# A change to a kernel

A Trainium2 kernel in raw Bass. Each change is traced through the code before it is run; then its result is given, and at the end why.

## The inputs

From the reference program:

~~~python
D_MODEL = 1024
BATCH = 1
SEQ = 512
DEPTH = 2
GRID_W = 64
CTX_LEN = 256
EPS = 1e-6
NEG_INF = -1e30
MIX_WIDTH = D_MODEL
A_GROUPS = 4
A_CHUNK = 128
A_WIDTH = MIX_WIDTH // 2
A_GDIM = A_WIDTH // A_GROUPS
B_HEADS = 8
B_WIDTH = MIX_WIDTH - A_WIDTH
B_HDIM = B_WIDTH // B_HEADS
NA_ROWS = 8
NA_COLS = 16
NA_QCB = NA_COLS
NA_KCB = 2 * NA_COLS
C_HEADS = 16
C_KV_HEADS = 4
C_HDIM = D_MODEL // C_HEADS
C_QBLOCK = 128
ROPE_THETA = 10000.0
D_FF = 2816
CONV_W = 3
N_EVEN = (DEPTH + 1) // 2
N_ODD = DEPTH // 2
IN_AB = 2 * A_WIDTH + 3 * B_WIDTH
IN_C = (C_HEADS + 2 * C_KV_HEADS) * C_HDIM
HEAD_DIM = 64
MLA_HEADS = 6
MLA_NOPE = 64
MLA_ROPE = 32
MLA_V = 64
MLA_QK = MLA_NOPE + MLA_ROPE
Q_LORA = 256
KV_LORA = 128
SWA_HEADS = 6
SWA_KV_HEADS = 2
SWA_GROUP = SWA_HEADS // SWA_KV_HEADS
WINDOW = 128
SB_HEADS = 4
BLOCK = 128
NUM_BUCKETS = 32
MAX_DISTANCE = 128
MLA_WIDTH = MLA_HEADS * MLA_V
SWA_WIDTH = SWA_HEADS * HEAD_DIM
SB_WIDTH = SB_HEADS * HEAD_DIM
def setup_inputs(seed=0):
    out = dict(first_inputs(seed))
    for name, value in second_inputs(seed + 1).items():
        if name != "x":
            out[name + "_2"] = value
    return out
def setup_inputs(seed=0):
    import zlib
    import numpy as np
    out = dict(_drawn_inputs(seed))
    spreads = {}
    factors = {'a_b_s': 2.946,
     'a_v_g': 5.291,
     'b_rpb': 5.953,
     'c_q_g': 8.0,
     'c_k_g': 8.0,
     'conv_b': 5.393,
     'q_a_norm_2': 8.0,
     'mla_q_norm_2': 8.0,
     'mla_k_norm_2': 8.0,
     'swa_q_norm_2': 7.894,
     'swa_k_norm_2': 8.0,
     'sinks_2': 200.0,
     'rel_bias_2': 2.862}
    for name, (base, spread) in spreads.items():
        noise = np.random.default_rng([zlib.crc32(name.encode()), seed]).standard_normal(out[name].shape)
        drawn = base * np.exp(spread * noise) if base else spread * noise
        out[name] = __import__('jax').numpy.asarray(drawn.astype(out[name].dtype))
    for name, factor in factors.items():
        out[name] = (out[name] * factor).astype(out[name].dtype)
    return out
~~~

## The kernel

This version passes the check below. Parts that the changes do not touch are left out, as marked.

~~~python
from contextlib import ExitStack
import itertools
import numpy as np
import concourse.bass as bass
from concourse import mybir
F32 = mybir.dt.float32
F32R = mybir.dt.float32r
I32 = mybir.dt.int32
ALU = mybir.AluOpType
ACT = mybir.ActivationFunctionType
AX_X = mybir.AxisListType.X
P = 128
# ... lines 13 to 16 left out
T0 = TX + TC
# ... lines 18 to 33 left out
COLS = {}
NCOL = 0
for _n, _k in (("c", 16), ("norm_g", 64), ("norm_g_2", 48), ("b_ada", 96), ("b_mod", 144),
               ("a_v_g", 4), ("qg", 1), ("kg", 1), ("swq", 2), ("swk", 2), ("mq", 4), ("mk", 4), ("q_a", 4),
               ("kv_a", 2), ("out_norm", 16), ("conv", 2 * 44 * 4), ("freq", 1), ("least", 31)):
    COLS[_n] = NCOL
    NCOL += _k
def parts(T):
# ... lines 42 to 48 stand in the diff
    def __init__(self, K):
        self.K, self.sem = K, K.sem
        self.base, self.c_next = dict(K.total), len(K.chunks)
        counts = self.counts()
        self.ring_before = K.ring_now
        if not self.keeps_ring:
            K.ring_now = None
        if "out_ready" in counts:
            K.ring_now = self.ring_T
        for name, n in counts.items():
            K.total[name] = K.total.get(name, 0) + n
# ... lines 60 to 62 left out
    def at(self, name, n=0):
        return self.base.get(name, 0) + n
# ... lines 65 to 72 left out
    def slot(self, T, i, n=None):
# ... lines 74 to 99 left out
        K = self.K
# ... lines 101 to 109 left out
        K, c = self.K, self.c_next
# ... lines 111 to 120 left out
    def pool(self, e): pass
def add_chunk(K, src, a, b, used):
    K.chunks.append((src, a, b, used))
def up_chunk(K, w, col, used, n=P):
# ... lines 125 to 127 left out
def load_chunk(K, sp, c, n=0, src=None):
    if c < K.loaded or c >= len(K.chunks):
        return
    K.loaded = c + 1
# ... lines 132 to 137 left out
def split_hi(K, act, c, n=0):
# ... lines 139 to 145 left out
def split_lo(K, pool, c, n=0):
# ... lines 147 to 152 left out
def chunk_ops(K, pe, c, n=0):
# ... lines 154 to 165 left out
        K = self.K
# ... lines 167 to 170 left out
        K = self.K
# ... lines 172 to 184 left out
class SiluRows(Phase):
    def __init__(self, K, vectors):
        self.vectors = vectors
        super().__init__(K)
    def counts(self):
        return {"rows_in": 16 * len(self.vectors), "silu_ready": len(self.vectors)}
    def sp(self, e):
        K = self.K
        self.ahead(e)
        e.wait_ge(self.sem["bias_ready"], self.at("bias_ready"))
        for v, c in enumerate(self.vectors):
            e.dma_start(K.ada_acc[:, v, :], K.io["c_rows"][c:c + 1, :].to_broadcast([P, D])).then_inc(K.sem["rows_in"], 16)
    def act(self, e):
        K = self.K
# ... lines 199 to 209 left out
class Begun(Phase):
    def __init__(self, K, pos):
        self.pos = pos
        super().__init__(K)
    def counts(self):
        return {"const_in": 16 * len(self.K.consts), "rpb_in": 16, "table_in": 16}
    def loaded(self, e):
        e.wait_ge(self.K.sem["const_in"], 16 * len(self.K.consts))
    def sp(self, e):
        K = self.K
        self.ahead(e)
        e.dma_start(self.pos, K.io["pos"].to_broadcast([P, TX])).then_inc(K.sem["table_in"], 16)
# ... lines 222 to 225 left out
    def pool(self, e):
        for c in range(HL):
            split_lo(self.K, e, c)
    def dve(self, e):
# ... lines 230 to 232 left out
        ins.then_inc(self.K.sem["dve_step"], 1)
        e.wait_ge(self.K.sem["dve_step"], self.K.step())
        self.loaded(e)
        e.tensor_scalar(self.K.sinks, self.K.sinks, -1.0, None, ALU.mult).then_inc(self.K.sem["dve_step"], 1)
        e.wait_ge(self.K.sem["dve_step"], self.K.step())
        e.wait_ge(self.K.sem["table_in"], self.at("table_in", 16))
class Ada:
    def __init__(self, K, tasks):
        self.K, self.tasks, self.t0, self.rows = K, tasks, K.ada_tasks, K.rows
        K.ada_tasks += len(tasks)
    def place(self, c):
        K = self.K
        return K.ada_raw[:, c % 2, :], K.sem[f"ada_in{c % 2}"], 16 * (c // 2 + 1)
    def load(self, sp, i, q, n=0):
        K, t = self.K, self.t0 + i
# ... lines 248 to 255 left out
        K, t = self.K, self.t0 + i
# ... lines 257 to 269 left out
    def finish(self, dve, i, n=0):
        K, t = self.K, self.t0 + i
        dve.wait_ge(K.sem["ada_used"], 8 * (t + 1) + n * 16)
        b = COLS["b_ada"] + 8 * (t + EARLY)
        for v, dst in enumerate(self.tasks[i]):
# ... lines 275 to 277 left out
def newton(ph, e, total, r, tmp, T, i, n=1):
    K = ph.K
    e.scalar_tensor_tensor(out=tmp, in0=total, scalar=n * EPS, in1=r, op0=ALU.add, op1=ALU.mult).then_inc(ph.free(T, i), 1)
    e.wait_ge(ph.free(T, i), ph.is_read(T, i))
    e.scalar_tensor_tensor(out=tmp, in0=tmp, scalar=-0.5 / n, in1=r, op0=ALU.mult, op1=ALU.mult).then_inc(K.sem["dve_step"], 1)
    e.wait_ge(K.sem["dve_step"], K.step())
    e.scalar_tensor_tensor(out=r, in0=tmp, scalar=1.5, in1=r, op0=ALU.add, op1=ALU.mult).then_inc(K.sem["dve_step"], 1)
    e.wait_ge(K.sem["dve_step"], K.step())
class Modulated(Phase):
    def product(self, k):
        n = 2 if self.T == T0 else 3
        a = k % n * self.T
        return self.K.t2[:, :, :].rearrange("p a t -> p (a t)")[:, a:a + self.T]
    def factor(self):
        return self.K.rstd
    def gains(self, e, s):
        K = self.K
        g, _, scale = self.pre[s]
        e.scalar_tensor_tensor(
            out=K.coef[:, 16 * s + 8:16 * s + 16], in0=K.mod[:, scale:scale + 8],
            scalar=1.0, in1=K.cols[:, g:g + 8], op0=ALU.add, op1=ALU.mult).then_inc(K.sem["dve_step"], 1)
        e.wait_ge(K.sem["dve_step"], K.step())
    def high(self, e):
        K = self.K
        for k in range(8):
            e.wait_ge(self.sem["xm_full"], self.at("xm_full", k + 1))
            for s, (a, w) in enumerate(parts(self.T)):
# ... lines 305 to 308 left out
    def low(self, e):
        K, T = self.K, self.T
        for i in range(9):
            if i < 8:
# ... lines 313 to 315 left out
                for s, (a, w) in enumerate(parts(T)):
                    ins = e.scalar_tensor_tensor(out=self.product(i)[:, a:a + w], in0=K.h[:, i, a:a + w],
                                                 scalar=K.coef[:, 16 * s + 8 + i:16 * s + 9 + i],
                                                 in1=self.factor()[:, a:a + w], op0=ALU.mult, op1=ALU.mult)
                ins.then_inc(self.sem["xm_full"], 1)
            if i > 0:
                k = i - 1
                e.wait_ge(self.sem["xm_hi"], self.at("xm_hi", k + 1))
                for s, (a, w) in enumerate(parts(T)):
# ... lines 325 to 329 left out
class Norm(Modulated):
    def __init__(self, K, T, post, pre):
        self.T, self.post, self.pre = T, post, pre
        self.norm_y = post is not None and post[0][0] is not None
        self.sums = self.norm_y + (pre is not None)
        super().__init__(K)
        self.y_read = K.y_read if post is not None else None
    def counts(self):
        c = self.ring_counts(self.T, self.sums)
        c.update(sq_ready=8 * self.sums, sq_used=7 * self.sums, r0_ready=self.sums)
        if self.post is not None:
            c.update(h_ready=8)
        if self.pre is not None:
            c.update(xm_full=8, xm_hi=8, x_ready=8)
        return c
    def h_there(self, act, k):
        if self.post is not None:
            act.wait_ge(self.sem["h_ready"], self.at("h_ready", k + 1))
    def rstd_free(self, act):
        pass
    def squares(self, act, n, src, ready):
        K, T = self.K, self.T
        for k in range(8):
            ready(act, k)
            if k >= 2:
                act.wait_ge(self.sem["sq_used"], self.at("sq_used", 7 * n + k - 1))
            act.activation(K.t1[:, k % 2, 0:T], src[:, k, 0:T], ACT.Square).then_inc(self.sem["sq_ready"], 1)
# ... lines 357 to 359 left out
    def act(self, e):
        K, T = self.K, self.T
        if self.norm_y:
            self.squares(e, 0, K.y, self.y_read)
        if self.pre is not None:
            self.squares(e, self.sums - 1, K.h, self.h_there)
            self.high(e)
    def pe(self, e):
        K, T = self.K, self.T
        for n in range(self.sums):
            self.take(e, T, n)
            for k in range(8):
                e.wait_ge(self.sem["sq_ready"], self.at("sq_ready", 8 * n + k + 1))
                for a, w in parts(T):
                    ins = e.matmul(self.slot(T, n)[:, a:a + w], K.mean_d[:, :], K.t1[:, k % 2, a:a + w],
                                   start=(k == 0), stop=(k == 7))
                ins.then_inc(self.sem["sq_used" if k < 7 else "out_ready"], 1)
            if n == 0 and self.sums == 2:
                self.hold(e, 25 if T == T0 else 32, 5)
    def rsqrt(self, e, n):
        e.wait_ge(self.sem["r0_ready"], self.at("r0_ready", n + 1))
        newton(self, e, self.slot(self.T, n), self.K.rstd[:, 0:self.T], self.K.t2[:, 1, 0:self.T], self.T, n)
    def dve(self, e):
        K, T = self.K, self.T
        for s, _ in enumerate(parts(T)):
            if self.post is not None:
                g, gate, factor = self.post[s]
                dst = K.coef[:, 16 * s:16 * s + 8]
# ... lines 388 to 391 left out
                ins.then_inc(K.sem["dve_step"], 1)
                e.wait_ge(K.sem["dve_step"], K.step())
# ... lines 394 to 397 left out
        if self.post is not None:
            for k in range(8):
                src = K.y[:, k, 0:T]
                self.y_read(e, k)
                if self.norm_y:
                    e.tensor_tensor(K.t2[:, k % 2, 0:T], src, K.rstd[:, 0:T], ALU.mult).then_inc(K.sem["dve_step"], 1)
                    e.wait_ge(K.sem["dve_step"], K.step())
                    src = K.t2[:, k % 2, 0:T]
                for s, (a, w) in enumerate(parts(T)):
                    ins = e.scalar_tensor_tensor(out=K.h[:, k, a:a + w], in0=src[:, a:a + w],
                                                 scalar=K.coef[:, 16 * s + k:16 * s + k + 1],
                                                 in1=K.h[:, k, a:a + w], op0=ALU.mult, op1=ALU.add)
                ins.then_inc(self.sem["h_ready"], 1)
        if self.pre is not None:
            if self.post is not None:
                e.wait_ge(self.sem["h_ready"], self.at("h_ready", 8))
            self.rsqrt(e, self.sums - 1)
            self.low(e)
class FirstNorm(Norm):
    def __init__(self, K, T, pre, tasks):
        self.tasks = tasks
        super().__init__(K, T, None, pre)
    def counts(self):
        c = super().counts()
        c.update(first_used=8 * len(self.tasks), first_row=1, first_col=1)
        return c
    def sp(self, e):
        K, n = self.K, len(self.tasks)
# ... lines 426 to 435 left out
    def pe(self, e):
        K, n = self.K, len(self.tasks)
        super().pe(e)
# ... lines 439 to 453 left out
    def h_there(self, act, k):
        act.wait_ge(self.K.sem["x_in"], 32)
    def act(self, e):
        K, n = self.K, len(self.tasks)
        self.squares(e, 0, K.h, self.h_there)
# ... lines 459 to 466 left out
    def dve(self, e):
        K = self.K
# ... lines 469 to 471 left out
        for t, dst in enumerate(self.tasks):
# ... lines 473 to 477 left out
        ins.then_inc(K.sem["dve_step"], 1)
        e.wait_ge(K.sem["dve_step"], K.step())
# ... lines 480 to 482 left out
class Squares:
# ... lines 484 to 486 left out
    def kind_counts(self):
        return {self.kind + "_sq": 8, self.kind + "_used": self.adds, self.kind + "_total": 1,
                self.kind + "_seen": sum(k is not None for k in self.order[:-1])}
    def square(self, k):
        n, T = (2, self.T) if self.T == T0 else (3, self.T)
        return self.K.t1[:, :, :].rearrange("p a t -> p (a t)")[:, k % n * T:k % n * T + T]
    def squared(self, e, k):
        K, n = self.K, 2 if self.T == T0 else 3
# ... lines 495 to 516 left out
    def pool(self, e):
        for k in range(self.added, self.adds):
            self.add(e, k)
        for c in self.split_after:
            split_lo(self.K, e, c)
    def summed(self, e):
        e.wait_ge(self.sem["ada_read"], self.ada_read)
        e.wait_ge(self.sem["bias_ready"], self.at("bias_ready"))
        def product(x, first, last):
            for a, w in parts(self.T):
                ins = e.matmul(self.total()[:, a:a + w], self.K.mean_d[:, :], x[:, a:a + w], start=first, stop=last)
# ... lines 528 to 536 left out
            elif k is not None:
                ins.then_inc(self.sem[self.kind + "_seen"], 1)
    def first_root(self, e):
        K, T = self.K, self.T
        for k in range(self.done, 8):
            self.squared(e, k)
        e.wait_ge(self.sem[self.kind + "_total"], self.at(self.kind + "_total", 1))
        e.activation(K.rstd[:, 0:T], self.total(), ACT.Abs_reciprocal_sqrt, bias=K.eps[:, 0:1]).then_inc(self.sem["r0_ready"], 1)
# ... lines 545 to 550 stand in the diff
        self.act_lo, self.ada_read, self.tile_done, out.norm = self.at("act_lo"), K.ada_tasks, self.y_read, self
# ... lines 552 to 558 stand in the diff
    def factor(self):
        return self.total()
    def scaled(self, k):
        if self.T == T0:
            return self.slot(T0, 1 + k % 2)
        return self.K.pf[:, (2 + k % 3) * BANK:(3 + k % 3) * BANK]
    def product(self, k):
        return super().product(k) if self.T == T0 else self.scaled(k)
    def tile(self, k):
        return self.K.y[:, k, 0:self.T]
    def pe(self, e):
        K, T = self.K, self.T
# ... lines 571 to 573 left out
        for k in range(8):
            e.wait_ge(self.sem["sq_ready"], self.at("sq_ready", k + 1))
            for a, w in parts(T):
                ins = e.matmul(self.slot(T, 0)[:, a:a + w], K.mean_d[:, :], K.t1[:, k % 2, a:a + w],
                               start=(k == 0), stop=(k == 7))
            ins.then_inc(self.sem["sq_used" if k < 7 else "out_ready"], 1)
    def act(self, e):
        K, T = self.K, self.T
        self.first_root(e)
# ... lines 583 to 589 stand in the diff
        r, tmp = K.rstd[:, 0:self.T], self.total()
        e.scalar_tensor_tensor(out=tmp, in0=total, scalar=EPS, in1=r, op0=ALU.add, op1=ALU.mult).then_inc(
            self.free(self.T, 0) if n else K.sem["dve_step"], 1)
        if n:
            e.wait_ge(self.free(self.T, 0), self.is_read(self.T, 0))
        else:
            e.wait_ge(K.sem["dve_step"], K.step())
        e.scalar_tensor_tensor(out=tmp, in0=tmp, scalar=-0.5, in1=r, op0=ALU.mult, op1=ALU.mult).then_inc(K.sem["dve_step"], 1)
        e.wait_ge(K.sem["dve_step"], K.step())
        e.scalar_tensor_tensor(out=tmp, in0=tmp, scalar=1.5, in1=r, op0=ALU.add, op1=ALU.mult).then_inc(K.sem["dve_step"], 1)
        e.wait_ge(K.sem["dve_step"], K.step())
    def dve(self, e):
        K, T = self.K, self.T
        for s, _ in enumerate(parts(T)):
            g, gate, _ = self.post[s]
            e.tensor_tensor(K.coef[:, 16 * s:16 * s + 8], K.mod[:, gate:gate + 8], K.cols[:, g:g + 8], ALU.mult).then_inc(K.sem["dve_step"], 1)
            e.wait_ge(K.sem["dve_step"], K.step())
# ... lines 607 to 613 stand in the diff
                ins = e.scalar_tensor_tensor(out=K.h[:, k, a:a + w], in0=t[:, a:a + w],
# ... lines 615 to 621 stand in the diff
    def __init__(self, K, pre):
        self.T, self.pre, out = TX, [pre], K.phases[-1]
        self.begin("sq", 7 if isinstance(out, Proj) else 6)
        super().__init__(K)
        self.tile_done, self.ada_read, self.act_lo = K.h_done, K.ada_tasks, self.at("act_lo")
        out.norm = self
    def counts(self):
        return dict(r0_ready=1, xm_full=8, xm_hi=8, x_ready=8, **self.kind_counts())
    def total(self):
        return self.K.pf[:, 6 * BANK:7 * BANK]
# ... lines 632 to 642 left out
    def dve(self, e):
        K = self.K
# ... lines 645 to 647 left out
        e.scalar_tensor_tensor(out=tmp, in0=self.total(), scalar=EPS, in1=r, op0=ALU.add, op1=ALU.mult).then_inc(K.sem["dve_step"], 1)
        e.wait_ge(K.sem["dve_step"], K.step())
        e.scalar_tensor_tensor(out=tmp, in0=tmp, scalar=-0.5, in1=r, op0=ALU.mult, op1=ALU.mult).then_inc(K.sem["dve_step"], 1)
        e.wait_ge(K.sem["dve_step"], K.step())
        e.scalar_tensor_tensor(out=tmp, in0=tmp, scalar=1.5, in1=r, op0=ALU.add, op1=ALU.mult).then_inc(K.sem["dve_step"], 1)
        e.wait_ge(K.sem["dve_step"], K.step())
        self.low(e)
class Gate:
    def __init__(self, gate, factor):
        self.gate, self.factor = gate, factor
    def begin(self, K, e):
        e.tensor_scalar(K.coef[:, 0:8], K.mod[:, self.gate:self.gate + 8], self.factor, None,
                        ALU.mult).then_inc(K.sem["dve_step"], 1)
        e.wait_ge(K.sem["dve_step"], K.step())
    def add(self, K, e, m, product):
        return e.scalar_tensor_tensor(out=K.h[:, m, 0:TX], in0=product, scalar=K.coef[:, m:m + 1],
                                      in1=K.h[:, m, 0:TX], op0=ALU.mult, op1=ALU.add)
class Proj(Phase):
    def __init__(self, K, T, w, jobs, x_wait=None, tasks=(), gate=None):
        self.lead = None
        self.T, self.x_wait, self.gate, self.norm, self.pool_first, self.table = T, x_wait, gate, None, None, None
# ... lines 669 to 677 left out
        super().__init__(K)
        self.ada = Ada(K, list(tasks))
        self.c0 = len(K.chunks)
        for i, ((col, n, tok, _), t, own) in enumerate(self.products):
            if t:
                continue
# ... lines 684 to 701 left out
        K, T = self.K, self.T
# ... lines 703 to 726 left out
        K = self.K
# ... lines 728 to 736 left out
    def pe(self, e):
        K, T = self.K, self.T
# ... lines 739 to 747 left out
        for k in range(8) if ws else ():
            self.x_wait(e, k)
            for i, (wh, wl) in enumerate(ws):
                n = self.products[i][0][1]
                for a, w in parts(T):
# ... lines 753 to 761 left out
        for i, ((_, n, _, _), tok, own) in list(enumerate(self.products))[pair:]:
            if i >= early:
                self.take(e, T, i)
            if tok is None:
                wh, wl = chunk_ops(K, e, own[0])
                for k in range(8):
                    if i == 0 and self.x_wait:
                        self.x_wait(e, k)
                    for a, w in parts(T):
# ... lines 771 to 789 left out
    def act(self, e):
        T = self.T
        if self.table:
            self.table.after(e, -1)
        for i, ((_, n, _, read), tok, own) in enumerate(self.products):
            if tok is None:
                if self.gate:
                    self.next_weights(e, i)
                    self.norm.squared(e, i - 1)
                    continue
# ... lines 800 to 827 left out
    def pool(self, e):
        for i in range(self.n):
            if self.pool_first and i == self.n // 2:
                self.pool_first(e)
            if self.norm:
                self.norm.add(e, i - 1)
                if i == 7:
                    continue
            split_lo(self.K, e, self.c0 + i + HL)
class Ffn(Phase):
    def __init__(self, K, T, w_up, w_down, a_col, g_col, conv, tasks, gate=None):
        self.gate, self.norm = gate, None
        self.T, self.w_up, self.w_down, self.a_col, self.g_col, self.conv = T, w_up, w_down, a_col, g_col, conv
        super().__init__(K)
# ... lines 842 to 852 left out
        K.y_read = K.h_done = lambda e, k: e.wait_ge(self.free(T, self.down_tile(GRP, k)), self.is_read(T, self.down_tile(GRP, k)))
    def counts(self):
        c = self.ring_counts(self.T, 12 * GRP)
        c.update(tap=4 * GRP if self.conv is not None else 0, gate=2 * GRP, prod=2 * GRP, act_hi=2 * GRP,
# ... lines 857 to 896 left out
        K = self.K
# ... lines 898 to 928 left out
    def pe(self, e):
        K, T = self.K, self.T
        def body(e, j, n):
            if j < GRP:
                if j == 0:
# ... lines 934 to 939 left out
                    for k in range(8):
                        e.wait_ge(self.sem["x_ready"], self.at("x_ready", k - 7))
                        for q, (wh, wl) in enumerate(ws):
                            for a, w in parts(T):
# ... lines 944 to 947 left out
                for q in range(4) if j > 0 else (2, 3):
# ... lines 949 to 951 left out
                    for k in range(8):
                        for a, w in parts(T):
# ... lines 954 to 977 left out
    def act(self, e):
        K, T = self.K, self.T
        def body(e, j, n):
            for i in range(2) if j < GRP else ():
# ... lines 982 to 994 left out
                if self.conv is not None:
                    e.wait_ge(self.free(T, t), self.is_read(T, t) + self.free_n(n))
                    e.activation(K.t2[:, i, 0:T], K.t2[:, i, 0:T], ACT.Silu).then_inc(self.sem["gate"], 1)
# ... lines 998 to 1008 left out
    def dve(self, e):
        K, T = self.K, self.T
        def body(e, j, n):
            ada = self.ada if self.has_ada(j) else None
            for i in range(2) if j < GRP else ():
                for q in (2 * i, 2 * i + 1):
# ... lines 1015 to 1029 left out
                    elif q % 2:
                        e.wait_ge(self.sem["gate"], self.at("gate", 2 * j + i + 1 + n * 4))
                        e.tensor_tensor(K.t1[:, i, 0:T], self.slot(T, t - 1), K.t2[:, i, 0:T], ALU.mult).then_inc(self.sem["prod"], 1)
# ... lines 1033 to 1059 left out
        ins.then_inc(self.K.sem["dve_step"], 1)
        e.wait_ge(self.K.sem["dve_step"], self.steps0 + 4 * j + q + 1 + n * 8)
    def pool(self, e):
        K, T = self.K, self.T
        def body(e, j, n):
            for i in range(2) if j < GRP else ():
                for q in (2 * i, 2 * i + 1):
                    split_lo(K, e, self.up_chunk_of(j, q) + HL, n)
                if self.conv is not None:
                    e.wait_ge(self.sem["gate"], self.at("gate", 2 * j + i + 1 + n * 4))
                    e.tensor_tensor(K.t1[:, i, 0:T], K.t1[:, i, 0:T], K.t2[:, i, 0:T], ALU.mult).then_inc(self.sem["prod"], 1)
                e.wait_ge(self.sem["act_hi"], self.at("act_hi", 2 * j + i + 1 + n * 4))
                e.tensor_tensor(K.alo[:, j % 2, i, 0:T], K.t1[:, i, 0:T],
                                         K.ahi[:, j % 2, i, 0:T].bitcast(F32), ALU.subtract).then_inc(self.sem["act_lo"], 1)
            if j > 0 and not (j == GRP and self.norm):
                for q in range(2):
                    split_lo(K, e, self.down_chunk_of(j, q) + HL, n)
        self.run(e, body)
# ... lines 1078 to 1081 left out
        K = self.K
# ... lines 1083 to 1086 left out
        ins.then_inc(K.sem["dve_step"], 1)
        e.wait_ge(K.sem["dve_step"], K.step())
# ... lines 1089 to 1092 left out
        e.reciprocal(K.bag[:, :, 1], K.bag[:, :, 1]).then_inc(K.sem["dve_step"], 1)
        e.wait_ge(K.sem["dve_step"], K.step())
# ... lines 1095 to 1099 left out
        K = self.K
# ... lines 1101 to 1108 left out
        c.update(ya_done=4)
        return c
    def dve(self, e):
        K = self.K
# ... lines 1113 to 1126 left out
        K = self.K
# ... lines 1128 to 1136 left out
    def __init__(self, K, srcs, T, ready, first=0):
        self.srcs, self.T, self.first, self.ready = srcs, T, first, ready
# ... lines 1139 to 1142 left out
        K, T = self.K, self.T
# ... lines 1144 to 1148 left out
        K, T = self.K, self.T
# ... lines 1150 to 1160 left out
class Attn(Phase):
    def __init__(self, K, groups, bias=None, keep=None):
# ... lines 1163 to 1221 left out
        K, bias = self.K, self.bias
# ... lines 1223 to 1242 left out
    def pool(self, e):
        bias = self.bias
        for i in range(4 if self.keep else 0, bias.n if bias else 0):
            if i == bias.free:
                self.settled(e)
            if i >= 4 and bias.raws < 4:
                e.wait_ge(self.sem["nm_ready"], self.at("nm_ready", self.used(i // 2 - 2)))
            self.prepare(e, i)
        if self.split:
            self.split.low(e)
# ... lines 1253 to 1257 left out
        K, n = self.K, len(self.steps)
# ... lines 1259 to 1369 left out
    def dve(self, e):
        K, n = self.K, len(self.steps)
# ... lines 1372 to 1384 left out
                    e.tensor_reduce(m, x[:, w:], AX_X, ALU.min).then_inc(K.sem["dve_step"], 1)
                    e.wait_ge(K.sem["dve_step"], K.step())
# ... lines 1387 to 1394 left out
                e.tensor_tensor(d, d, K.causal[:, :], ALU.add).then_inc(K.sem["dve_step"], 1)
                e.wait_ge(K.sem["dve_step"], K.step())
            e.tensor_reduce(nm, x, AX_X, ALU.max, negate=True).then_inc(self.sem["nm_ready"], 1)
        def normal(s, j):
            total, r = self.stat(1, s, j), self.stat(2, s, j)
            e.wait_ge(self.sem["p_exp"], self.at("p_exp", self.ub[s] + j + 1))
            if self.group(s).sinks:
                e.tensor_tensor(total, total, self.stat(3, s, j), ALU.add).then_inc(K.sem["dve_step"], 1)
                e.wait_ge(K.sem["dve_step"], K.step())
            e.reciprocal(r, total).then_inc(K.sem["dve_step"], 1)
            e.wait_ge(K.sem["dve_step"], K.step())
            e.tensor_scalar(self.p(s, j), self.p(s, j), r, None, ALU.mult).then_inc(self.sem["p_ready"], 1)
        def normal_both(s):
            c = [6 * kind + 2 * (s % self.ns) for kind in range(4)]
            total, r, sink = (K.stat[:, c[k]:c[k] + 2] for k in (1, 2, 3))
            e.wait_ge(self.sem["p_exp"], self.at("p_exp", self.ub[s + 1]))
            if self.group(s).sinks:
                e.tensor_tensor(total, total, sink, ALU.add).then_inc(K.sem["dve_step"], 1)
                e.wait_ge(K.sem["dve_step"], K.step())
            e.reciprocal(r, total).then_inc(K.sem["dve_step"], 1)
            e.wait_ge(K.sem["dve_step"], K.step())
# ... lines 1416 to 1436 left out
class HeadNorm(Phase):
    def __init__(self, K, T, tiles, start=None, chunks=()):
        self.T, self.tiles, self.start = T, tiles, start
# ... lines 1440 to 1454 left out
        c.update(sq_ready=n, r0_ready=n, qn_ready=n, qc_ready=sum(t["rope"] is not None for t in self.tiles))
# ... lines 1456 to 1459 left out
    def pe(self, e):
        K, T = self.K, self.T
        for i, (kind, j) in enumerate(self.order):
# ... lines 1463 to 1480 left out
            elif kind == "sum":
                e.wait_ge(self.sem["sq_ready"], self.at("sq_ready", j + 1))
# ... lines 1483 to 1493 left out
        K, T = self.K, self.T
# ... lines 1495 to 1506 left out
    def act(self, e):
        K, T = self.K, self.T
        self.settled(e)
        e.wait_ge(self.sem["out_ready"], self.at("out_ready"))
        def tile(j):
# ... lines 1512 to 1517 left out
            e.activation(K.t1[0:t["dst"].shape[0], j % 2, 0:T], t["dst"], ACT.Square).then_inc(self.sem["sq_ready"], 1)
        def guess(j):
            i, t = self.place["sum", j], self.tiles[j]
# ... lines 1521 to 1531 left out
    def dve(self, e):
        K, T = self.K, self.T
        e.wait_ge(self.sem["cs_ready"], self.at("cs_ready"))
        def norm(j):
            i, t = self.place["sum", j], self.tiles[j]
# ... lines 1537 to 1541 left out
        def rotate(j):
# ... lines 1543 to 1550 left out
            e.wait_ge(K.sem["dve_step"], K.step())
            e.wait_ge(self.sem["qc_ready"], self.at("qc_ready", j + 1))
            e.tensor_tensor(t["dst"][:, 0:TX], K.t2[0:f, j % 2, 0:TX], src, ALU.add).then_inc(self.free(T, i), 1)
# ... lines 1554 to 1558 left out
    def pool(self, e):
        K = self.K
        e.wait_ge(self.sem["cs_ready"], self.at("cs_ready"))
        for j in range(len(self.tiles) + 1):
            if j < len(self.tiles) and self.chunks:
                split_lo(K, e, self.c0 + j + HL)
            if j < len(self.tiles) and self.tiles[j]["rope"]:
                t = self.tiles[j]
                e.wait_ge(self.sem["qn_ready"], self.at("qn_ready", j + 1))
                if j >= 2:
                    e.wait_ge(self.free(self.T, self.place["rot", j - 2]), self.is_read(self.T, self.place["rot", j - 2]))
                e.tensor_tensor(K.t2[0:t["dst"].shape[0], j % 2, 0:TX], t["dst"][:, 0:TX], t["rope"][1], ALU.mult).then_inc(self.sem["qc_ready"], 1)
class GroupNorm(Phase):
# ... lines 1572 to 1578 left out
        return dict(gn_sq=3, gn_col=2, r0_ready=2, gn_ready=2)
    def square(self, i):
        return self.K.t1[:, :, :].rearrange("p a t -> p (a t)")[:, i * TX:i * TX + TX]
    def squared(self, e, i):
        if i < 3:
            e.wait_ge(*self.read[i])
            e.activation(self.square(i), self.tiles[i], ACT.Square).then_inc(self.sem["gn_sq"], 1)
    def total(self, g):
        return self.K.pf[:, (6 + g) * BANK:(7 + g) * BANK]
    def guess(self, g):
        return self.K.t2[:, :, :].rearrange("p a t -> p (a t)")[:, g * TX:g * TX + TX]
    def sums(self, e):
        e.wait_ge(self.sem["bias_ready"], self.at("bias_ready"))
        for i, g in enumerate((0, 0, 1)):
            e.wait_ge(self.sem["gn_sq"], self.at("gn_sq", i + 1))
            ins = e.matmul(self.total(g), self.K.ones[:, :], self.square(i), start=(i != 1), stop=(i > 0))
            if i > 0:
                ins.then_inc(self.sem["gn_col"], 1)
    def act(self, e):
        for g, (_, _, n) in enumerate(self.groups):
            e.wait_ge(self.sem["gn_col"], self.at("gn_col", g + 1))
# ... lines 1600 to 1602 left out
        K = self.K
# ... lines 1604 to 1606 left out
            e.scalar_tensor_tensor(out=x, in0=x, scalar=n * EPS, in1=r, op0=ALU.add, op1=ALU.mult).then_inc(K.sem["dve_step"], 1)
            e.wait_ge(K.sem["dve_step"], K.step())
            e.scalar_tensor_tensor(out=x, in0=x, scalar=-0.5 / n, in1=r, op0=ALU.mult, op1=ALU.mult).then_inc(K.sem["dve_step"], 1)
            e.wait_ge(K.sem["dve_step"], K.step())
            e.scalar_tensor_tensor(out=x, in0=x, scalar=1.5, in1=r, op0=ALU.add, op1=ALU.mult).then_inc(K.sem["dve_step"], 1)
# ... lines 1612 to 1662 left out
class BiasTable(Phase):
# ... lines 1664 to 1677 left out
    def signs(self, e, first, end):
        K = self.K
        for b in range(first, end):
            if b == 0:
                e.wait_ge(self.sem["rel_ready"], self.at("rel_ready", 1))
            if b >= 2:
                e.wait_ge(self.sem["sign_used"], self.at("sign_used", b - 1))
            c = COLS["least"] + b
            e.activation(self.sign(b), K.t2[:, 0, 0:TX], ACT.Sign, bias=K.cols[:, c:c + 1]).then_inc(self.sem["sign_ready"], 1)
    def distances(self, e):
# ... lines 1688 to 1710 left out
        e.tensor_tensor(rel, rel, own, ALU.add).then_inc(self.sem["rel_ready"], 1)
        e.wait_ge(self.sem["rel_ready"], self.at("rel_ready", 1))
# ... lines 1713 to 1716 left out
    def dve(self, e):
# ... lines 1718 to 1721 left out
        for b in range(31):
            e.wait_ge(self.sem["sign_ready"], self.at("sign_ready", b + 1))
# ... lines 1724 to 1726 left out
            ins.then_inc(self.sem["sign_used"], 1)
            e.wait_ge(self.sem["sign_used"], self.at("sign_used", b + 1))
# ... lines 1729 to 1745 left out
class Stick(Phase):
# ... lines 1747 to 1770 left out
    def pe(self, e):
# ... lines 1772 to 1776 left out
        e.wait_ge(self.sem["table_in"], self.at("table_in"))
# ... lines 1778 to 1875 left out
class MixNorm(Phase):
# ... lines 1877 to 1887 left out
    def total(self):
        return self.K.pf[:, 7 * BANK:8 * BANK]
    def square(self, e, g):
        for i in self.span(g):
            e.activation(self.squares[i], self.tiles[i], ACT.Square).then_inc(self.sem["mix_sq"], 1)
    def sums(self, e, g):
        if g > 0:
            e.wait_ge(self.sem["mix_read"], self.at("mix_read", g))
        span = self.span(g)
        for i in span:
            e.wait_ge(self.sem["mix_sq"], self.at("mix_sq", i + 1))
            ins = e.matmul(self.total(), self.K.ones[:, :], self.squares[i], start=(i == span[0]), stop=(i == span[-1]))
        ins.then_inc(self.sem["mix_total"], 1)
    def root(self, e, g):
        e.wait_ge(self.sem["mix_total"], self.at("mix_total", g + 1))
        e.activation(self.roots[g], self.total(), ACT.Abs_reciprocal_sqrt, bias=self.K.eps[:, 0:1],
                     scale=1.0 / self.groups[g][2]).then_inc(self.sem["mix_r0"], 1)
    def apply(self, e, g):
        K, n, r = self.K, self.groups[g][2], self.roots[g]
        tmp = self.squares[self.span(g)[-1]]
        e.wait_ge(self.sem["mix_r0"], self.at("mix_r0", g + 1))
        e.scalar_tensor_tensor(out=tmp, in0=self.total(), scalar=n * EPS, in1=r, op0=ALU.add, op1=ALU.mult).then_inc(self.sem["mix_read"], 1)
        e.wait_ge(self.sem["mix_read"], self.at("mix_read", g + 1))
# ... lines 1911 to 1914 left out
        for i in self.span(g):
            e.scalar_tensor_tensor(out=self.tiles[i], in0=self.tiles[i], scalar=self.gains[i], in1=r, op0=ALU.mult,
                                   op1=ALU.mult).then_inc(self.sem["mix_done"], 1)
    def high(self, e):
        for i in range(5):
            e.wait_ge(self.sem["mix_done"], self.at("mix_done", i + 1))
            e.activation(self.K.xhi[:, self.first[i], 0:TX], self.tiles[i], ACT.Copy).then_inc(self.sem["begun_hi"], 1)
    def low(self, e):
        for i in range(5):
            k = self.first[i]
            e.wait_ge(self.sem["begun_hi"], self.at("begun_hi", i + 1))
            e.tensor_tensor(self.K.xlo[:, k, 0:TX], self.tiles[i], self.K.xhi[:, k, 0:TX].bitcast(F32),
                            ALU.subtract).then_inc(self.sem["begun_lo"], 1)
    def ready(self, e):
        e.wait_ge(self.sem["begun_lo"], self.at("begun_lo", 5))
class LastNorm(Phase):
# ... lines 1931 to 1935 left out
    def total(self):
        return self.K.pf[:, 6 * BANK:7 * BANK]
    def square(self, i):
        return self.K.t1[:, :, :].rearrange("p a t -> p (a t)")[:, i * TX:i * TX + TX]
    def sums(self, e):
        for i in range(3):
            e.wait_ge(self.sem["sq_ready"], self.at("sq_ready", i + 1))
            e.matmul(self.total(), self.K.ones[:, :], self.square(i), start=(i == 0), stop=(i == 2)).then_inc(self.sem["sq_used"], 1)
    def act(self, e):
        K = self.K
        e.wait_ge(self.sem["o_done"], self.at("o_done"))
        for i in range(3):
            e.activation(self.square(i), self.tiles[i], ACT.Square).then_inc(self.sem["sq_ready"], 1)
        e.wait_ge(self.sem["sq_used"], self.at("sq_used", 3))
# ... lines 1950 to 1954 left out
    def dve(self, e):
        K, r, tmp = self.K, self.K.rstd[:, 0:TX], self.K.t2[:, 0, 0:TX]
        e.wait_ge(self.sem["r0_ready"], self.at("r0_ready", 1))
        e.scalar_tensor_tensor(out=tmp, in0=self.total(), scalar=384 * EPS, in1=r, op0=ALU.add, op1=ALU.mult).then_inc(K.sem["dve_step"], 1)
# ... lines 1959 to 1965 left out
    def pool(self, e):
        K = self.K
        for i in range(3):
            e.wait_ge(self.sem["mix_hi"], self.at("mix_hi", i + 1))
            e.tensor_tensor(K.xlo[:, i, 0:TX], self.tiles[i], K.xhi[:, i, 0:TX].bitcast(F32),
                            ALU.subtract).then_inc(self.sem["mix_lo"], 1)
class MlaNorm(Phase):
# ... lines 1973 to 1998 left out
    def pe(self, e):
        K = self.K
        def add(j):
            e.wait_ge(self.sem["sq_ready"], self.at("sq_ready", j + 1))
# ... lines 2003 to 2008 left out
            ins.then_inc(self.sem["sq_used"], 1)
# ... lines 2010 to 2034 left out
        e.wait_ge(self.sem["mix_read"], self.mix.at("mix_read", 2))
# ... lines 2036 to 2046 left out
    def act(self, e):
# ... lines 2048 to 2051 left out
        e.activation(self.square(0), self.raw_pe, ACT.Square).then_inc(self.sem["sq_ready"], 1)
        for j, x in enumerate(self.tiles):
            i = self.order.index(x)
            e.wait_ge(self.sem["out_ready"], self.at("out_ready", i + 1))
            if j >= 2:
                e.wait_ge(self.sem["sq_used"], self.at("sq_used", j - 1))
            e.activation(self.square(j + 1), self.slot(TX, i), ACT.Square).then_inc(self.sem["sq_ready"], 1)
# ... lines 2059 to 2062 left out
        e.wait_ge(self.sem["sq_used"], self.at("sq_used", 9))
# ... lines 2064 to 2066 left out
    def dve(self, e):
# ... lines 2068 to 2077 left out
        for j, (kind, g) in enumerate(self.tiles):
            i = self.order.index((kind, g))
            e.wait_ge(self.sem["sq_ready"], self.at("sq_ready", j + 2))
# ... lines 2081 to 2088 left out
        total, r, tmp = self.sums(), K.rstd[0:96, 0:TX], self.tmp
        e.scalar_tensor_tensor(out=tmp, in0=total, scalar=96 * EPS, in1=r, op0=ALU.add, op1=ALU.mult).then_inc(K.sem["dve_step"], 1)
# ... lines 2091 to 2103 left out
    def pool(self, e):
        K = self.K
        e.wait_ge(self.sem["cs_ready"], self.at("cs_ready"))
        for i in range(3):
            if i == 0:
                e.wait_ge(self.sem["pe_gained"], self.at("pe_gained", 1))
            else:
                e.wait_ge(self.free(TX, i - 1), self.is_read(TX, i - 1))
            src = self.rot_src(i)
            e.tensor_tensor(self.like(src, self.turned(i)), src, self.like(src, K.cosT), ALU.mult).then_inc(self.sem["qc_ready"], 1)
        self.mix.low(e)
# ... lines 2115 to 2156 left out
def build(nc, io, out, stop=None):
# ... lines 2158 to 2162 left out
    with ExitStack() as ctx:
# ... lines 2164 to 2316 left out
        def tile1(dst, gain, rope, n=64, sums=None):
            return dict(dst=dst, gain=K.cols[0:dst.shape[0], gain:gain + 1], rope=rope, n=n,
                        sum=K.ones64[:, :] if sums is None else sums,
# ... lines 2320 to 2440 left out
class Load(Phase):
# ... lines 2442 to 2446 left out
    def sp(self, e):
        self.ahead(e)
        self.drained(e)
        e.wait_ge(self.sem["h_ready"], self.at("h_ready"))
        e.wait_ge(self.K.sem["ada_read"], self.tasks)
        for dst, src in self.what:
            e.dma_start(dst, src).then_inc(self.K.sem["table_in"], 16)
    def dve(self, e):
        e.wait_ge(self.sem["table_in"], self.at("table_in", 16 * len(self.what)))
    def pool(self, e):
        if self.pool_reads:
            e.wait_ge(self.sem["table_in"], self.at("table_in", 16 * len(self.what)))
# ... lines 2459 to 2492 left out
def lay_out(a):
# ... lines 2494 to 2505 left out
    def heads_in(w, order, first, axis):
        index = np.arange(w.shape[axis])
# ... lines 2508 to 2596 left out
~~~

## The check

Each version is built for the chip and then run in the instruction-level simulator with its race detector on. The run must end, and the outputs must be finite and agree with the reference within bounds. A version can fail by a data race, a semaphore race, a deadlock, NaN or inf, wrong values, a read of memory that it has not written, or a refusal by the build. The simulator fills memory that was never written with NaN and refuses most reads of bytes that still belong to an earlier tile.

## Change 1, to the kernel above

~~~diff
--- before.py
+++ after.py
@@ -42,7 +42,7 @@
     return [(0, TX)] if T == TX else [(0, TX), (TX, TC)]
 EXTRA_SEMS = ["pe_gained", "mla_r", "qn_ready", "qc_ready", "gn_ready", "ang_ready", "cs_ready", "bias_ready", "bias_kept", "z_ready",
               "st_abs", "st_e", "st_nl", "a_ready", "lg_ready", "st_exp", "so_ready", "st_done", "mw_in", "rpb_in",
-              "st_used", "table_in", "y_sq", "y_used", "y_total", "sq_total", "y_seen", "sq_seen", "sq_sq", "gn_sq", "gn_col", "mix_sq", "mix_total", "mix_r0", "mix_read", "mix_done", "begun_hi", "begun_lo", "rel_ready", "sign_ready", "sign_used"]
+              "st_used", "table_in", "y_sq", "y_used", "y_total", "sq_total", "y_seen", "sq_seen", "sq_sq", "gn_sq", "gn_col", "term_ready", "h_added", "mix_sq", "mix_total", "mix_r0", "mix_read", "mix_done", "begun_hi", "begun_lo", "rel_ready", "sign_ready", "sign_used"]
 AREA = 4 * 4 * T0 + 3072
 class Phase:
     keeps_ring = False
@@ -545,6 +545,7 @@
         for c in self.split_after:
             split_hi(K, e, c)
 class InnerNorm(Squares, Norm):
+    SHARED = (1, 3, 5)
     def __init__(self, K, T, post, pre, out):
         self.begin("y", 7 if isinstance(out, Proj) else 5 if T == T0 else 6)
         super().__init__(K, T, post, pre)
@@ -552,7 +553,7 @@
     def counts(self):
         c = super().counts()
         c.update(self.ring_counts(self.T, 1))
-        c.update(sq_ready=8, sq_used=7, **self.kind_counts())
+        c.update(sq_ready=8, sq_used=7, h_ready=5, term_ready=3, h_added=3, **self.kind_counts())
         return c
     def total(self):
         return self.K.pf[:, 6 * BANK:6 * BANK + self.T]
@@ -583,7 +584,22 @@
         self.squares(e, 0, K.h, self.h_there)
         self.high(e)
     def rstd_free(self, act):
-        act.wait_ge(self.sem["h_ready"], self.at("h_ready", 8))
+        act.wait_ge(self.sem["h_ready"], self.at("h_ready", 5))
+    def h_there(self, e, k):
+        shared = sum(x < k for x in self.SHARED)
+        if k in self.SHARED:
+            e.wait_ge(self.sem["h_added"], self.at("h_added", shared + 1))
+        else:
+            e.wait_ge(self.sem["h_ready"], self.at("h_ready", k - shared + 1))
+    def term(self, i):
+        n = 2 if self.T == T0 else 3
+        return self.K.t2[:, :, :].rearrange("p a t -> p (a t)")[:, i % n * self.T:i % n * self.T + self.T]
+    def pool(self, e):
+        super().pool(e)
+        for i, k in enumerate(self.SHARED):
+            h = self.K.h[:, k, 0:self.T]
+            e.wait_ge(self.sem["term_ready"], self.at("term_ready", i + 1))
+            e.tensor_tensor(h, h, self.term(i), ALU.add).then_inc(self.sem["h_added"], 1)
     def root(self, e, n, total):
         K = self.K
         e.wait_ge(self.sem["r0_ready"], self.at("r0_ready", n + 1))
@@ -607,7 +623,17 @@
             self.gains(e, s)
         self.root(e, 0, self.total())
         for k in range(8):
-            t = self.scaled(k)
+            if k in self.SHARED:
+                i = self.SHARED.index(k)
+                if i >= 2 and T == T0:
+                    e.wait_ge(self.sem["h_added"], self.at("h_added", i - 1))
+                for s, (a, w) in enumerate(parts(T)):
+                    ins = e.scalar_tensor_tensor(out=self.term(i)[:, a:a + w], in0=K.y[:, k, a:a + w],
+                                                 scalar=K.coef[:, 16 * s + k:16 * s + k + 1],
+                                                 in1=self.total()[:, a:a + w], op0=ALU.mult, op1=ALU.mult)
+                ins.then_inc(self.sem["term_ready"], 1)
+                continue
+            t = self.scaled(k - sum(x < k for x in self.SHARED))
             e.tensor_tensor(t, K.y[:, k, 0:T], self.total(), ALU.mult).then_inc(K.sem["dve_step"], 1)
             e.wait_ge(K.sem["dve_step"], K.step())
             for s, (a, w) in enumerate(parts(T)):
@@ -615,7 +641,7 @@
                                              scalar=K.coef[:, 16 * s + k:16 * s + k + 1],
                                              in1=K.h[:, k, a:a + w], op0=ALU.mult, op1=ALU.add)
             ins.then_inc(self.sem["h_ready"], 1)
-        e.wait_ge(self.sem["h_ready"], self.at("h_ready", 8))
+        e.wait_ge(self.sem["h_ready"], self.at("h_ready", 5))
         self.root(e, 1, self.slot(T, 0))
         self.low(e)
 class PreNorm(Squares, Modulated):
~~~

### Trace

**Step 1. The diff, hunk by hunk.**
- `EXTRA_SEMS`: adds the names `term_ready` and `h_added`.
- `InnerNorm.SHARED = (1, 3, 5)`: a class constant.
- `counts`: `h_ready` becomes 5, `term_ready` 3 and `h_added` 3.
- `rstd_free`: its target moves from 8 to 5. `h_there` is overridden. `term` names a piece of `K.t2`. A new `pool` adds `term` into `K.h[:, k]`.
- `dve`: for k in 1, 3, 5 one `scalar_tensor_tensor` writes `term(i)`. The others use `scaled` with a compacted index.
- `dve` end: the wait on `h_ready` moves from 8 to 5.

**Step 2. Do the counts match the increments?** Tiles 0, 2, 4, 6, 7 reach `ins.then_inc(self.sem["h_ready"], 1)`, which is 5. Tiles 1, 3, 5 reach `continue` after `term_ready`, which is 3, and Pool increments `h_added` 3 times. `super().counts()` carries `h_ready=8` from `Norm`, and the later `c.update(... h_ready=5 ...)` replaces it. Phase bases come from `K.total`, which sums these counts, so a later `at("h_ready")` such as the one in `Load` follows the new total. Each skipped `dve_step` increment goes with a skipped `K.step()`. Everything balances.

**Step 3. `h_there` by hand.**
- k=0: shared 0, `h_ready` 1.
- k=1: `h_added` 1.
- k=2: shared 1, `h_ready` 2, the second DVE increment.
- k=3: `h_added` 2. k=4: `h_ready` 3. k=5: `h_added` 3.
- k=6: shared 3, `h_ready` 4. k=7: `h_ready` 5.

Each target names the increment of that very tile. Only DVE increments `h_ready` and `term_ready`, and only Pool increments `h_added`, so no printed wait can be met by a different producer.

**Step 4. Size and slots of `term`.** TX is 512 and TC 256 by the inputs, so T0 is 768. `product` already slices the flattened `K.t2` in two pieces of T0 or three of TX. 2*768 = 3*512 = 1536 elements, so `term` stays inside under the same layout.
- T0: i=0 uses elements 0..767, i=1 uses 768..1535, i=2 uses 0..767 again.
- TX: the three pieces are distinct.

Could DVE overwrite term 0 while Pool reads it? At i=2 with T0 the line `e.wait_ge(self.sem["h_added"], self.at("h_added", i - 1))` waits for 1, the completion of Pool's first add. That closes the reuse.

**Step 5. Earlier users of `K.t2`.** `Ffn` has ACT and Pool touching `K.t2`, so does the first term write meet them? DVE first passes `root(e, 0, ...)`, which waits for `r0_ready` 1. ACT raises that in `first_root` after waiting for `y_total`, which PE raises after the square sums. Those sums need Pool's adds and ACT's squares. Earlier work on all three engines therefore lies behind that wait. A table kept in `K.t2` across a TX norm would sit in lines left out; none of the printed lines shows one.

**Step 6. Pool's order and data.** Pool runs `super().pool(e)`, which is `Squares.pool`: the adds, then `split_lo`. Its adds come before the total that DVE needs. `split_lo` follows ACT's `split_hi`, which ACT already executes before its squares of `K.h`. The bodies of both are left out. On the printed order no edge runs from Pool's splits to a later `h_added`, so no cycle appears.

For each term Pool waits `term_ready` i+1 before reading `term(i)`. All pieces of T are written by then: the increment sits on the last part, and the earlier part precedes it on VectorE, whose queue the Trainium skill's PSUM page states as strict FIFO. The old value of `K.h[:, k]` came from an earlier phase, ordered by the chain of step 5.

**Step 7. Operand legality.** The new DVE instruction reads `K.y`, a per-partition `K.coef` scalar and `self.total()`, and writes `K.t2`. Could `K.y` be PSUM, giving two PSUM tensor inputs? Eight tiles of 768 fp32 take 24576 bytes per partition and PSUM has 16384, so `K.y` is SBUF and only `total()` is PSUM. That respects the limit in the Trainium skill's PSUM page of one PSUM tensor input for VectorE. Pool's add has `K.h` and `K.t2`, which existing Pool code such as `Ffn.pool` (`K.t2`) uses; no PSUM enters. `K.h` of 24576 bytes is SBUF likewise.

**Step 8. Does DVE read shared `K.h` tiles before Pool finishes?** `low` reads `K.h[:, i, ...]` for all eight, yet the end of `dve` waits only `h_ready` 5. That looks open. `root(e, 1, ...)` comes between, and it waits for `r0_ready` 2. The second guess needs PE's total, which needs `sq_ready` 8, and ACT squares tile 5 only after `h_added` 3. All three Pool adds thus precede `low`. The same chain covers the T0 `product` in `K.t2`, written over terms 2 and 1.

**Step 9. `rstd` and the PSUM temporaries.** `rstd_free` at 5 means DVE finished tile 7. `root(0)`, the reader of `rstd`, is behind it, so ACT may write the second guess. `root(1)` overwrites `total()` only after `r0_ready` 2, behind the k=5 term that reads it.

Compacted `scaled` indices are 0, 1, 2, 3, 4. T0 alternates slots 1, 2, 1, 2, 1; TX uses banks 2, 3, 4, 2, 3. Between two writes of one slot stand another tile's product and its `dve_step` wait, so the spacing is at least the old one. No new bank is touched.

**Step 10. Values.** `K.coef` was finished under a `dve_step` wait, and `total()` holds the refined root after the last wait in `root`. The term is (y*coef)*root, and Pool adds the old h. This equals the former result up to rounding. Both parts of T0 use `16 * s + k` as before.

**Step 11. Weighing.** The riskiest access is DVE's read of `K.h[:, 5]` in `low` after Pool's write; it is closed by `e.wait_ge(self.sem["r0_ready"], self.at("r0_ready", n + 1))` together with the `h_added` waits of `h_there`. The slot reuse at i=2 has its own wait. What remains open is only unseen use of `K.t2` across TX norms and the bodies of the split functions. The forecast is that the version passes.

Verdict before the run: it passes the check (chance of passing: 85 in 100).

### Result

The version passed the check. It also gave the right result on a Trainium2 chip.

## Why change 1 passed

A near version failed with a data race:

~~~text
RaceCondition: Single-core race (core 0)
WRITE(psum) without proper synchronization with prior op READ(psum) which is DVE instruction #532, but this WRITE is only synchronized with DVE instructions through #531.
Prior Instruction I-19449 : DVE TensorScalarPtr wait:S[dve_step]>=107 out=[dt.float32@s_h_set:[[6144, 128], [1, 512]]] in=[dt.float32@psum_set+1024:[[4096, 128], [1, 512]], dt.float32@s_coef_set:[[32, 128], [1, 1]], dt.float32@s_h_set:[[6144, 128], [1, 512]]] op0=AluOpType.mult reverse0=False op1=AluOpType.add reverse1=False apply_transpose=False is_tensor_scalar_addr=False is_scalar_tensor_tensor=True is_tensor_tensor_scan=False negate_second_output=False 
[cut]
~~~

From that version to this one:

~~~diff
--- before.py
+++ after.py
@@ -634,5 +634,5 @@
                 ins.then_inc(self.sem["term_ready"], 1)
                 continue
-            t = self.scaled(k)
+            t = self.scaled(k - sum(x < k for x in self.SHARED))
             e.tensor_tensor(t, K.y[:, k, 0:T], self.total(), ALU.mult).then_inc(K.sem["dve_step"], 1)
             e.wait_ge(K.sem["dve_step"], K.step())
~~~

The place that could most easily have broken is the T0 path, where `scaled` gives `self.slot(T0, 1 + k % 2)`, only two PSUM slots. The new `continue` for k in 1, 3, 5 removes those tiles' product and `dve_step` wait. The line that keeps the slots apart is `t = self.scaled(k - sum(x < k for x in self.SHARED))`: tiles 0, 2, 4, 6, 7 get slots 1, 2, 1, 2, 1. Each slot's next write follows a waited product of another tile, issued after the reads of that slot.

With `scaled(k)` the slots are 1, 1, 1, 1, 2. After tile 0's product and its wait, the `K.h` update reads slot 1. Tile 1 adds only a `term_ready` increment, which DVE does not wait on, and tile 2's product writes slot 1 again.

The message fits: DVE #532 is a first-part (512 wide) update reading `psum_set+1024`, and the write is ordered only through #531, likely the waited product. The reader is tile 0, since `s_h_set` and `s_coef_set` carry no offset. The writer is cut off; in the code the next write of slot 1 is tile 2's product. The rule, that a PSUM write must be synchronized with a prior DVE read, comes from the message.

The trace in hindsight. Step 9 decided it: "T0 alternates slots 1, 2, 1, 2, 1" and "another tile's product and its `dve_step` wait" recount correctly, and this is what the near version lacks. For TX the banks are 2, 3, 4, 2, 3, with two products between. The 5, 3 and 3 counts also recount. T0 of 768 in step 4 rests on left-out definitions; the message's `K.h` row of 6144 supports it, as 8 times 768. Step 5 on other users of `K.t2` and step 6 on the split functions rested on left-out lines. The pass settles those doubts for the checked run, and the chip gave the right result as well.

To carry over. When some trips of a loop over alternating PSUM slots move to another path, list the slots the remaining trips use and check that a waited instruction still stands between each slot's last read and its next write. A loop index that skips trips can turn alternation into reuse of one slot.
